# A change to a kernel

A Trainium2 kernel in raw Bass. Each change is traced through the code before it is run; then its result is given, and at the end why.

## The inputs

From the reference program:

~~~python
D_MODEL = 1024
BATCH = 1
SEQ = 512
DEPTH = 2
N_HEADS = 16
HEAD_DIM = 64
A_HEADS = 8
B_HEADS = 8
MOBA_BLOCK = 256
MOBA_TOPK = 3
MOBA_Q_CHUNK = 64
IDX_HEADS = 16
IDX_DIM = 64
DSA_TOPK_MAX = 256
DSA_Q_CHUNK = 128
DILATED_PATTERNS = ((128, 1), (512, 4), (2048, 16))
REL_BUCKETS = 32
REL_MAX_DIST = 128
D_FF = 2816
CONV_WIDTH = 3
RMS_EPS = 1e-6
DEPTH_2 = 1
CTX_LEN = 256
GRID_W = 64
BRANCH_WIDTH = 512
N_BRANCH = 3
A_KV_HEADS = 2
WINDOW = 128
B_KV_HEADS = 2
C_HEADS = 4
C_DK = 128
C_DV = 128
CHUNK = 64
BLOCK = 128
CONV_W = 3
ROPE_THETA = 10000.0
AXIS_ROPE_DIM = HEAD_DIM // 2
N_MOD = 6
EPS = 1e-6
NEG_BIG = -1e30
PROJ_SIZES = (A_HEADS * HEAD_DIM, A_KV_HEADS * HEAD_DIM, A_KV_HEADS * HEAD_DIM,
              B_HEADS * HEAD_DIM, B_KV_HEADS * HEAD_DIM, B_KV_HEADS * HEAD_DIM,
              C_HEADS * C_DK, C_HEADS * C_DK, C_HEADS * C_DK, C_HEADS * C_DV, C_HEADS * C_DV,
              N_BRANCH * D_MODEL)
PROJ_WIDTH = sum(PROJ_SIZES)
def setup_inputs(seed=0):
    out = dict(first_inputs(seed))
    for name, value in second_inputs(seed + 1).items():
        if name != "x":
            out[name + "_2"] = value
    return out
def setup_inputs(seed=0):
    import zlib
    import numpy as np
    out = dict(_drawn_inputs(seed))
    spreads = {}
    factors = {'idx_k_norm': 4.696,
     'attn_norm': 2.96,
     'final_norm': 2.809,
     'ctx_2': 4.4,
     'b_mod_2': 2.826,
     'norm_mix_2': 7.284,
     'norm_ffn_2': 9.971,
     'sink_a_2': 8.0,
     'qn_b_2': 8.0,
     'kn_b_2': 8.0,
     'gn_c_2': 8.0,
     'b_dw_2': 23.633}
    for name, (base, spread) in spreads.items():
        noise = np.random.default_rng([zlib.crc32(name.encode()), seed]).standard_normal(out[name].shape)
        drawn = base * np.exp(spread * noise) if base else spread * noise
        out[name] = jnp.asarray(drawn.astype(out[name].dtype))
    for name, factor in factors.items():
        out[name] = (out[name] * factor).astype(out[name].dtype)
    return out
~~~

## The kernel

This version passes the check below. Parts that the changes do not touch are left out, as marked.

~~~python
import math
from contextlib import ExitStack
import numpy as np
import concourse.bass as bass
from concourse import mybir
F = mybir.dt.float32
R = mybir.dt.float32r
U8 = mybir.dt.uint8
ALU = mybir.AluOpType
ACT = mybir.ActivationFunctionType
AX = mybir.AxisListType
S = 512
D = 1024
KD = 8
DFF = 2816
HALF = 11
# ... lines 17 to 23 left out
N_SLOT = HALF * 128
# ... lines 25 to 47 left out
        for half in range(2):
# ... lines 49 to 83 left out
    def up(self, step, by=1):
        self.n += by
        self.value[step] = self.n
        return self.sem, by
    def at(self, step):
        return self.sem, 0 if self.counting else self.value[step]
# ... lines 90 to 97 left out
        self.do, self.seen = do, {}
    def wait_ge(self, sem, value):
        if self.seen.get(id(sem), 0) < value:
            self.do.wait_ge(sem, value)
            self.seen[id(sem)] = value
# ... lines 103 to 106 left out
def build_in(nc, t, out, ctx):
    signals = []
    def signal(name):
        signals.append(Signal(ctx.enter_context(nc.semaphore(name))))
        return signals[-1]
# ... lines 112 to 125 left out
    psum = ctx.enter_context(nc.psum_tensor("psum", [128, 4096], F))
    ps = [psum[:, i * 1024:i * 1024 + 1024] for i in range(4)]
    bank = [psum[:, i * 512:i * 512 + 512] for i in range(8)]
# ... lines 129 to 136 left out
    XT = sb("XT", [128, KD, S])
    hH = sb("hH", [128, KD, S], R)
    hL = sb("hL", [128, KD, S], R)
    NR, NH = 3, 3
    ring_at = top[0]
    rawb = [sb(f"raw{i}", [128, N_SLOT]) for i in range(NR)]
    wHb = [sb(f"wH{i}", [128, N_SLOT], R) for i in range(NH)]
    wLb = [sb(f"wL{i}", [128, N_SLOT], R) for i in range(NH)]
# ... lines 145 to 147 left out
    modT = sb("modT", [128, 48, 2])
    sc1 = sb("sc1", [128, 64])
    sq = [sb(f"sq{i}", [128, S]) for i in range(2)]
    rs = sb("rs", [128, S])
# ... lines 152 to 179 left out
    gH = sb("gH", [128, HALF, S], R)
    gL = sb("gL", [128, HALF, S], R)
# ... lines 182 to 194 left out
    wHx, wLx = [[sb(f"w{x}x{i}", [128, D], R, at=mark1 + HALF * S * 4 + 6144 + 4096 * (2 * i + (x == "L")))
                 for i in range(2)] for x in "HL"]
# ... lines 197 to 212 left out
    nothing = sb("nothing", [128, 1])
# ... lines 214 to 256 left out
    mH = sb("mH", [128, KD, S], R)
    mLs = [sb(f"mL{k}", [128, S], R) for k in range(7)] + [sb("mL7", [128, S], R, at=hc_at + 8192)]
# ... lines 259 to 271 left out
    def M(name, a=0, b=None):
        lo, hi = SM[name]
        return sm[:, lo + a:(hi if b is None else lo + b)]
# ... lines 275 to 279 left out
    d_ctx, d_band, d_dec, d_lm, d_out = (signal(f"d_{x}") for x in ("ctx", "band", "dec", "lm", "out"))
    d_rope, d_park, d_back = several("d_rope", 2), signal("d_park"), several("d_back", 4)
    w_hi, w_lo, gemm = signal("w_hi"), signal("w_lo"), signal("gemm")
    ev_a, ev_v = signal("ev_a"), signal("ev_v")
    eps_s, x_s, sq_s, ss_v, ss_p, tot = (signal(x) for x in ("eps_s", "x_s", "sq_s", "ss_v", "ss_p", "tot"))
    rs_ln, rs_s, hf_s, hh_s, hs_s, hl_v, hl_p = (
        signal(x) for x in ("rs_ln", "rs_s", "hf_s", "hh_s", "hs_s", "hl_v", "hl_p"))
    tab, tab_v = signal("tab"), signal("tab_v")
    ik_sq, ik_mm, ik_ln, ik_rs, ik_k, ik_t, ik_w = (
        signal(x) for x in ("ik_sq", "ik_mm", "ik_ln", "ik_rs", "ik_k", "ik_t", "ik_w"))
    sc_mm, sc_rl, sc_acc, tk_s = signal("sc_mm"), signal("sc_rl"), signal("sc_acc"), signal("tk_s")
    vt_mm, vt_c = signal("vt_mm"), signal("vt_c")
    at_b = signal("at_b")
    at_s, at_bz, at_i, at_m, at_x, at_r, at_p, at_t, at_c, at_pv, at_fh, at_low = (
        signal("at_" + x) for x in ("s", "bz", "i", "m", "x", "r", "p", "t", "c", "pv", "fh", "low"))
    ah_p = signal("ah_p")
    up_s, rt_mm, rt_c = signal("up_s"), signal("rt_mm"), signal("rt_c")
    cv_a, cv_v, sg_a, sg_p, gh_s, gl_s = (signal(x) for x in ("cv_a", "cv_v", "sg_a", "sg_p", "gh_s", "gl_s"))
    sg2, sgv = signal("sg2"), signal("sgv")
    d_c, mo_c, mo_v = several("d_c", 2), signal("mo_c"), signal("mo_v")
    bl, rr_mm, rr_a = signal("bl"), signal("rr_mm"), signal("rr_a")
    rp_mm, rp_u, rp_c, rp_d = (signal(x) for x in ("rp_mm", "rp_u", "rp_c", "rp_d"))
    hn_s, hn_mm, hn_ln, hn_rs, hn_x = (signal(x) for x in ("hn_s", "hn_mm", "hn_ln", "hn_rs", "hn_x"))
    t6_mm, t6_c = signal("t6_mm"), signal("t6_c")
    g_k, g_fa, g_fv, g_fe, g_lt, g_lh, g_ll = (signal("g_" + x) for x in ("k", "fa", "fv", "fe", "lt", "lh", "ll"))
    g_kt, g_cu, g_e, g_kd, g_dc, g_E, g_kv, g_st = (
# ... lines 306 to 312 stand in the diff
    units = weight_units()
    at = {u: n for n, u in enumerate(units)}
    def size(n):
        name = units[n][0]
        return KTS[name], (16 if name == "wi" else 128)
    apart = {at["up2", 22]: 0, at["up2", 1]: 1}
    def flat_of(buf, n):
        kt, nc_ = size(n)
        if n in apart and buf is wHb:
            return wHx[apart[n]][:]
        if n in apart and buf is wLb:
            return wLx[apart[n]][:]
        return buf[n % 3][:, :kt * nc_]
    def tiles_of(buf, n):
        return flat_of(buf, n).rearrange("p (k c) -> p k c", k=size(n)[0])
    def low_at(n):
        return w_lo.at(n)
    def sp_raw(sp, n):
        if n < len(units):
            if n >= NR:
                sp.wait_ge(*low_at(n - NR))
            sp.do.dma_start(flat_of(rawb, n), t[units[n][0]][units[n][1]]).then_inc(*d_raw[n % NR].up(n, 16))
    def ac_high(ac, n):
        if n < len(units):
            ac.wait_ge(*d_raw[n % NR].at(n))
            if n in apart:
                ac.wait_ge(*gemm.at(at["wout", 0]))
            elif n >= NH:
                ac.wait_ge(*gemm.at(n - NH))
            ac.do.activation(flat_of(wHb, n), flat_of(rawb, n), ACT.Copy).then_inc(*w_hi.up(n))
# ... lines 343 to 347 left out
    def pe_steps(pe, n, parts, group):
        H, L, kt = tiles_of(wHb, n), tiles_of(wLb, n), size(n)[0]
        pe.wait_ge(*low_at(n))
        for k in range(kt):
# ... lines 352 to 356 left out
            if k == kt - 1:
                ins.then_inc(*gemm.up(n))
# ... lines 359 to 363 left out
    def tiles(z):
        return lambda k: z[:, k, :]
    def norm_ready(pe, z, split):
        def ready(k):
            pe.wait_ge(*hl_v.at((z, k, 1) if z == "ffn2" else (z, k)))
        return tiles(split[0]), tiles(split[1]), ready
    def h_part(pe, z, o):
        high, low, ready = norm_ready(pe, z, (hH, hL))
        return high, low, o, ready
    def c_part(pe, o):
        high, low, ready = norm_ready(pe, "ctx", (hcH, hcL))
        return high, low, o, ready
# ... lines 376 to 380 left out
    def add_square(lane, own, z, k, n):
# ... lines 382 to 384 left out
        lane.do.tensor_tensor(ssum[:, :n], ssum[:, :n], sq[k % 2][:, :n], ALU.add).then_inc(*own.up((z, k)))
    def pe_total(pe, z, n):
        pe.wait_ge(*(ss_v if z == "attn0" else ss_p).at((z, 5)))
        pe.do.matmul(bank[7][:, :n], C("ones"), ssum[:, :n], start=True, stop=False)
        pe.wait_ge(*sq_s.at((z, 6)))
        pe.do.matmul(bank[7][:, :n], C("ones"), sq[0][:, :n], start=False, stop=False)
        pe.wait_ge(*sq_s.at((z, 7)))
        pe.do.matmul(bank[7][:, :n], C("ones"), sq[1][:, :n], start=False, stop=True).then_inc(*tot.up(z))
    def ac_scale(ac, z, n, to=rs):
        ac.wait_ge(*tot.at(z))
        ac.wait_ge(*eps_s.at(0))
        ac.do.activation(to[:, :n], bank[7][:, :n], ACT.Ln, scale=1.0 / D,
# ... lines 397 to 402 stand in the diff
        ac.wait_ge(*ss_p.at((z, k - 2)))
        ac.do.activation(sq[k % 2][:, tokens(t)], xt(k)[:, tokens(t)], ACT.Square).then_inc(*sq_s.up((z, k, t)))
# ... lines 405 to 410 stand in the diff
        if k == 7:
            ins.then_inc(*tot.up((z, t)))
    def ac_half_scale(ac, z, t):
        ac.wait_ge(*tot.at((z, t)))
        ac.wait_ge(*eps_s.at(0))
        ac.do.activation(rs[:, tokens(t)], bank[7][:, tokens(t)], ACT.Ln, scale=1.0 / D,
# ... lines 417 to 422 stand in the diff
        ve.do.scalar_tensor_tensor(hf[k % 2][:, tokens(t)], xt(k)[:, tokens(t)], gf[:, k:k + 1], rs[:, tokens(t)], ALU.mult,
                                   ALU.mult).then_inc(*hf_s.up(("ffn2", k, t)))
    def ac_half_high(ac, k, t):
        ac.wait_ge(*hf_s.at(("ffn2", k, t)))
        ac.do.activation(hH[:, k, tokens(t)], hf[k % 2][:, tokens(t)], ACT.Identity,
                         bias=shift_f(k)).then_inc(*hh_s.up(("ffn2", k, t)))
    def ve_half_low(ve, k, t):
        ve.wait_ge(*hh_s.at(("ffn2", k, t)))
        ve.do.scalar_tensor_tensor(hL[:, k, tokens(t)], hf[k % 2][:, tokens(t)], shift_f(k),
                                   hH[:, k, tokens(t)].bitcast(F), ALU.add, ALU.subtract).then_inc(*hl_v.up(("ffn2", k, t)))
    def ac_gain(ac, z, k):
        ac.do.activation(hH[:, k, :], xt(k), ACT.Identity, scale=M(z, k, k + 1)).then_inc(*hh_s.up((z, k)))
    def ve_gain(ve, z, k):
        ve.wait_ge(*hh_s.at((z, k)))
        ve.do.scalar_tensor_tensor(hL[:, k, :], xt(k), M(z, k, k + 1), hH[:, k, :].bitcast(F), ALU.mult,
                                   ALU.subtract).then_inc(*hl_v.up((z, k)))
    def pe_factor(pe, layer):
        pe.wait_ge(*rs_s.at(f"attn{layer}"))
        for i in range(4):
            ins = pe.do.transpose(bank[7][:, i * 16:i * 16 + 16], rs[0:16, i * 128:i * 128 + 128],
# ... lines 443 to 449 left out
    def xt(k):
        return XT[:, k, :]
    def sp_begin(sp):
        def x_tiles(i):
            sp.do.dma_start(XT[:, 2 * i:2 * i + 2, :], t["xT"][:, 2 * i:2 * i + 2, :]).then_inc(*d_x[i].up(0, 16))
# ... lines 455 to 502 left out
    def ve_table(ve):
        ve.wait_ge(*tab.at(0))
        ve.wait_ge(*d_mrow.at(0))
        ve.do.tensor_tensor(mrow[:, 0:512], bank[4][0:32, :], mrow[:, 0:512], ALU.add).then_inc(*tab_v.up(0))
        ve.do.tensor_tensor(mrow[:, 512:TOEP], bank[5][0:32, 0:TOEP - 512], mrow[:, 512:TOEP],
                            ALU.add).then_inc(*tab_v.up(1))
    class Unit:
        def __init__(self, layer, u, name, index, kind, c, half=0):
# ... lines 511 to 533 left out
    def layer_order(a):
        if a.layer == 1:
            out_ = [("ticks", 24)]
            per = [(3, 3)] * 28 + [(2, 2)] * 6 + [(0, 0)]
            last = 8 + 32
        else:
# ... lines 540 to 543 left out
            last = 2 + 32
# ... lines 545 to 563 left out
    def pe_fill(pe, layer):
# ... lines 565 to 569 left out
        def mixed(half):
            def ready(k):
                pe.wait_ge(*at_low.at((attn[layer].key, 4 * half + k)))
            return lambda k: mixH[:, 4 * half + k, :], lambda k: mixL[:, 4 * half + k, :], ready
        for x in fill[layer]:
# ... lines 575 to 578 left out
            if x.kind == "wo":
                high, low, ready = mixed(x.half)
                part = (high, low, x.bank, ready)
            else:
                part = h_part(pe, f"attn{layer}", x.bank[0:16, :] if x.kind == "wi" else x.bank)
# ... lines 584 to 598 left out
    def ac_fill(ac, layer):
        def turn(x):
# ... lines 601 to 604 left out
            for b in range(4):
                ins = ac.do.activation(vR[:, x.c % 3, b, :], x.bank[:, b * 128:b * 128 + 128], ACT.Identity,
                                       scale=rsT[:, b, 0:1])
# ... lines 608 to 748 left out
    def ac_index(ac, n):
# ... lines 750 to 753 left out
        ac.do.activation(rl[:, n % 2, :, :W], ps[2 + n % 2].rearrange("p (u n) -> p u n", u=2)[:, :, :W], ACT.Relu,
                         scale=0.125).then_inc(*sc_rl.up(n))
# ... lines 756 to 1112 left out
    def x_before(key, m):
        mix = {"dn0": ("wo0", 1), "dn1": ("wo1", 1), "dn2": "wout"}
        if key == "wout":
            return d_back[m // 2].at(0)
        if key[1]:
            return x_s.at(((key[0], 0), m))
        if key[0] == "wo0":
            return d_x[m // 2].at(0)
        return x_s.at(((("dn0", 1) if key[0] == "wo1" else mix[key[0]]), m))
    def ve_add(ve, key, m, b, n):
        ve.wait_ge(*gemm.at(n))
        ve.wait_ge(*x_before(key, m))
        ve.do.tensor_tensor(xt(m), b, xt(m), ALU.add).then_inc(*x_s.up((key, m)))
# ... lines 1126 to 1139 left out
    def ve_mods(ve, layer, these):
        for u in these:
            W_ = mbuf[u % 4]
            ve.wait_ge(*d_mod[u % 4].at(u))
            for r_ in range(mod_rows(u)):
                ve.wait_ge(*mo_c.at((layer, r_)))
                last = r_ == mod_rows(u) - 1
                if not last and u:
                    ve.wait_ge(*mo_v.at((u - 1, 0)))
                ve.do.tensor_tensor_reduce(W_[:] if last else mjunk[:], W_[:], cbc[r_][:], 1.0, M("bmod", u, u + 1),
                                           ALU.mult, ALU.add, modT[:, u, r_:r_ + 1]).then_inc(*mo_v.up((u, r_)))
# ... lines 1151 to 1169 left out
    def ffn_free(lane, layer):
        if layer == 0:
            lane.wait_ge(*gemm.at(at["wo0", 15]))
# ... lines 1173 to 1175 left out
        elif layer == 1:
            lane.wait_ge(*gemm.at(at["wo1", 15]))
            lane.wait_ge(*at_pv.at(("C1", 7)))
            lane.wait_ge(*at_low.at(("C1", 7)))
        else:
            lane.wait_ge(*gemm.at(at["wout", 7]))
            lane.wait_ge(*m_l.at(7))
            lane.wait_ge(*x_s.at(("wout", 7)))
    def pe_ffn(pe, layer):
        up, down, z = f"up{layer}", f"dn{layer}", normed[layer]
# ... lines 1186 to 1189 left out
        for half in range(2):
            for j in range(HALF):
                n = half * HALF + j
                for what, u, b in (("v", n, j % 2), ("g", 22 + n, 2 + j % 2)):
                    if layer == 2 and (n, what) in first_units:
                        continue
                    read = cv_v if layer == 2 else up_s
# ... lines 1197 to 1200 left out
                    elif layer == 2:
                        pe.wait_ge(*x_s.at(("wout", 7)))
                    elif what == "v":
                        pe.wait_ge(*at_m.at((attn[layer].key, 31, 1)))
                    else:
                        pe.wait_ge(*x_s.at(((f"wo{layer}", 1), 7)))
                    pe_unit(pe, at[up, u], h_part(pe, z, bank[b]))
                    if layer < 2 and n == 0 and what == "v":
                        pe_total(pe, z, S)
# ... lines 1210 to 1215 stand in the diff
                    pe.wait_ge(*x_s.at(((down, 0), (6, 7, 5)[m])))
                else:
                    pe.wait_ge(*(x_s.at(("wout", (6, 7, 5)[m])) if layer == 2 else at_low.at((attn[layer].key, 7))))
                steps = pe_steps(pe, at[down, half * 8 + m], [(tiles(gH), tiles(gL), bank[4 + m % 3], ready)], 1)
                if m == 0:
# ... lines 1221 to 1227 left out
                    pe_end_sums(pe)
                if m:
                    for x in (first, steps) if m == 1 else (steps,):
                        for _ in x:
                            pass
# ... lines 1233 to 1238 stand in the diff
        pe.do.matmul(bank[7], C("ones"), ssum[:], start=True, stop=False)
        pe.wait_ge(*sq_s.at(("end1", 6)))
        pe.do.matmul(bank[7], C("ones"), sq[0][:], start=False, stop=False)
        pe.wait_ge(*x_s.at((("dn1", 1), 5)))
# ... lines 1243 to 1252 left out
    def pe_first_units(pe):
        pe.wait_ge(*m_v.at((7, 2)))
        ns = [(at["up2", n if what == "v" else 22 + n], b) for (n, what), b in first_units.items()]
        def part(b, t):
            return (lambda k: hH[:, k, tokens(t)], lambda k: hL[:, k, tokens(t)], bank[b][:, tokens(t)],
                    lambda k: pe.wait_ge(*hl_v.at(("ffn2", k, t))))
        for n, _ in ns:
            pe.wait_ge(*low_at(n))
        for k in range(KD):
            for n, b in ns:
                pe_tile(pe, n, part(b, 0), k)
# ... lines 1264 to 1271 left out
    def ac_ffn(ac, layer):
        up, down, z = f"up{layer}", f"dn{layer}", normed[layer]
# ... lines 1274 to 1277 left out
        else:
            ac_half_scale(ac, z, 0)
            ac.wait_ge(*x_s.at(("wout", 6)))
            ac_half_square(ac, z, 6, 1)
            for k in range(KD):
                ac_half_high(ac, k, 0)
                if k == 2:
                    ac.wait_ge(*x_s.at(("wout", 7)))
# ... lines 1286 to 1290 left out
        for half in range(2):
            for j in range(HALF):
                n = half * HALF + j
                q = j % 2
                for what, u, b, dst in (("v", n, q, cv), ("g", 22 + n, 2 + q, cg_)):
# ... lines 1296 to 1298 left out
                    else:
                        ac.wait_ge(*gemm.at(at[up, u]))
# ... lines 1301 to 1306 left out
                    ac.do.activation(dst[q][:], bank[b] if layer == 2 else scaled[what][:], ACT.Identity, scale=M(cw, j0 * 44 + u, j0 * 44 + u + 1),
                                     bias=M(cb, u, u + 1)).then_inc(*cv_a.up((layer, n, what)))
                ac.wait_ge(*cv_v.at((layer, n, "g")))
# ... lines 1310 to 1313 left out
                if half == 1:
                    ac.wait_ge(*gemm.at(at[down, 7]))
                ac.do.activation(gH[:, j, :], sg[q][:], ACT.Copy).then_inc(*gh_s.up((layer, n)))
# ... lines 1317 to 1320 left out
            if half == 1:
                ac.do.preload_act_table_set("natural_log")
            elif layer == 1:
                ac.wait_ge(*d_ctx.at(0))
                ac_last_total(ac, "ctx")
# ... lines 1326 to 1331 stand in the diff
                    ac_scale(ac, "ctx", CTX, rc)
                if half == 1:
                    ac.wait_ge(*x_s.at(((down, 1), m)))
                    if layer == 1:
                        gain = M("final", m, m + 1)
                        if m == 0:
                            ac.wait_ge(*cv_v.at((1, 21, "g")))
                            ac.do.activation(ssum_g[:], xt(m), ACT.Square, scale=gain).then_inc(*sg2.up(m))
                        else:
                            if m == 1:
                                ac.wait_ge(*cv_v.at((1, 21, "v")))
                            else:
                                ac.wait_ge(*sgv.at(m - 1))
                            ac.do.activation(hf[0][:], xt(m), ACT.Square, scale=gain).then_inc(*sg2.up(m))
                        if m == 7:
                            ac.wait_ge(*hl_v.at(("ctx", 7)))
                            ac.do.activation(sq_eps[:], xt(m), ACT.Square, scale=math.sqrt(EPS)).then_inc(*sg2.up("eps"))
                    if m == 0:
                        ac_last_total(ac, onward[layer])
                    if layer == 0:
                        ac.wait_ge(*gemm.at(at["up0", 43]))
                        ac_gain(ac, "attn1", m)
                    ac_square(ac, onward[layer], m, xt(m))
                    if m == 7:
                        ac_high(ac, at[down, 15] + 3)
# ... lines 1357 to 1362 left out
    def ve_ffn(ve, layer, scale=None):
        up, down, z = f"up{layer}", f"dn{layer}", normed[layer]
        cw = small[layer][0]
        taps = (TAPS2 if layer == 2 else TAPS1)[1:]
        if layer < 2:
            ffn_free(ve, layer)
            ve.wait_ge(*rs_s.at(z))
        else:
            ve.wait_ge(*m_p.at((7, 2)))
            for t in range(2):
                ve.wait_ge(*rs_s.at((z, t)))
# ... lines 1374 to 1379 left out
                ve_half_low(ve, KD - 1, t)
        for half in range(2):
            for j in range(HALF):
                n = half * HALF + j
                q = j % 2
                for what, u, b, dst in (("v", n, q, cv), ("g", 22 + n, 2 + q, cg_)):
                    d, of_ = dst[q], bank[b]
                    if layer < 2:
                        of_ = scaled[what]
                        ve.wait_ge(*gemm.at(at[up, u]))
                        if n:
                            ve.wait_ge(*cv_v.at((layer, n - 1, what)))
                        ve.do.tensor_tensor(of_[:], bank[b], rs[:], ALU.mult).then_inc(*up_s.up((layer, n, what)))
                    ve_low(ve, at[up, u] + 3)
                    ve.wait_ge(*cv_a.at((layer, n, what)))
                    for i, (off, tap) in enumerate(taps):
                        w_ = M(cw, tap * 44 + u, tap * 44 + u + 1)
                        to, of = (d[:, off:], of_[:, :S - off]) if off > 0 else (d[:, :S + off], of_[:, -off:])
                        if i:
                            ve.wait_ge(*cv_v.at((layer, n, what, 0)))
                        ve.do.scalar_tensor_tensor(to, of, w_, to, ALU.mult, ALU.add).then_inc(
                            *cv_v.up((layer, n, what) if i else (layer, n, what, 0)))
                if layer < 2:
# ... lines 1403 to 1408 stand in the diff
                    ve_add(ve, (down, half), m, bank[4 + m % 3], n)
                else:
                    ve.wait_ge(*gemm.at(n))
                    ve.wait_ge(*x_before((down, half), m))
                    ve.do.scalar_tensor_tensor(xt(m), bank[4 + m % 3], scale(m), xt(m), ALU.mult,
                                               ALU.add).then_inc(*x_s.up(((down, half), m)))
                if not (layer == 1 and half == 1 and m == 7):
                    ve_low(ve, n + 3)
                if half == 1 and layer == 1 and 0 < m < 7:
# ... lines 1418 to 1420 left out
                    ve.do.tensor_tensor(ssum_g[:], ssum_g[:], hf[0][:], ALU.add).then_inc(*sgv.up(m))
# ... lines 1422 to 1425 left out
                if half == 1 and layer == 1 and m == 6:
                    ve.wait_ge(*sgv.at(6))
                    ve.wait_ge(*ss_p.at(("end1", 5)))
                    ve.do.scalar_tensor_tensor(ssum_g[:], ssum[:], EPS, ssum_g[:], ALU.mult, ALU.add).then_inc(*sgv.up("sum"))
                    ve.wait_ge(*sgv.at("sum"))
                    ve.wait_ge(*sq_s.at(("end1", 6)))
                    ve.do.scalar_tensor_tensor(ssum_g[:], sq[0][:], EPS, ssum_g[:], ALU.mult, ALU.add).then_inc(*sgv.up("eps"))
# ... lines 1433 to 1436 left out
    def ve_context(ve, m):
        if m == 0:
            ffn1_hidden_done(ve)
            ve.wait_ge(*mod_last(23))
            ve.do.scalar_tensor_tensor(gc, modT[:, 8:16, 1], 1.0, M("mix2"), ALU.add, ALU.mult).then_inc(*bl.up("gc"))
            ve.wait_ge(*bl.at("gc"))
            ve.wait_ge(*rs_s.at("ctx"))
# ... lines 1444 to 1452 left out
    def po_ffn(po, layer):
        if layer == 2:
            po.wait_ge(*hl_v.at(("ffn2", KD - 1, 1)))
        else:
            ffn_free(po, layer)
        for half in range(2):
            for j in range(HALF):
                n, q = half * HALF + j, j % 2
                po.wait_ge(*sg_a.at((layer, n)))
                po.wait_ge(*cv_v.at((layer, n, "v")))
# ... lines 1463 to 1471 left out
    def sp_ffn(sp, layer):
        up, down = f"up{layer}", f"dn{layer}"
# ... lines 1474 to 1480 left out
        for half in range(2):
# ... lines 1482 to 1491 left out
    def ffn0_done(lane):
        lane.wait_ge(*gemm.at(at["dn0", 15]))
        lane.wait_ge(*gl_s.at((0, 1, HALF - 1)))
        lane.wait_ge(*x_s.at((("dn0", 1), 7)))
# ... lines 1496 to 1499 left out
    def ready_x(ve, key):
        return lambda k: ve.wait_ge(*x_s.at((key, k)))
    def ffn1_done(lane):
        lane.wait_ge(*gemm.at(at["dn1", 15]))
# ... lines 1504 to 1544 left out
    def po_rope(po, key):
# ... lines 1546 to 1550 left out
        po.do.tensor_tensor(dst, dst, rope_temp(key)[:], ALU.add).then_inc(*rp_d.up(key))
    def head_rows(key):
        if key == "kx":
            return ktmp[1], S, M("kn"), hsq[key], hrs[key], bank[2]
        if key == "kc":
            return bkT[:, S:], CTX, M("kn"), hsq[key], hrs[key], bank[3][:, :CTX]
# ... lines 1557 to 1566 left out
    def ac_head_log(ac, key):
        _, _, _, _, factor, b = head_rows(key)
        ac.wait_ge(*hn_mm.at(key))
        ac.do.activation(factor, b, ACT.Ln, scale=1.0 / 64, bias=eps_t[:, 0:1]).then_inc(*hn_ln.up(key))
    def ac_head_factor(ac, key):
        factor = head_rows(key)[4]
        ac.wait_ge(*hn_ln.at(key))
        ac.do.activation(factor, factor, ACT.Exp, scale=-0.5).then_inc(*hn_rs.up(key))
    def ve_head(ve, key):
        src, _, gain, _, factor, _ = head_rows(key)
        ve.wait_ge(*hn_rs.at(key))
        ve.wait_ge(*bl.at("qn"))
# ... lines 1579 to 1589 stand in the diff
            ins.then_inc(*tell)
    def pe_turn6(pe, key, src, b0, b1):
        for c in range(6):
            ins = pe.do.transpose(b128((b0, b1)[c // 3], c % 3), src[:, c * 128:c * 128 + 128], ident)
        ins.then_inc(*t6_mm.up(key))
# ... lines 1595 to 1598 left out
    def pe_block2(pe):
        ns = [unit2(*x) for x in front2]
        pe.wait_ge(*up_s.at((1, 21, "g")))
        for i, n in enumerate(ns):
            pe.wait_ge(*low_at(n))
            if i == 2:
                pe.wait_ge(*x_s.at((("dn1", 1), 7)))
            for k in range(KD):
                pe_tile(pe, n, c_part(pe, bank[2 * i + 1][:, :CTX]), k)
            if i == 0:
                pe_last_sums(pe)
        for slot in range(KD + 4):
            for i, n in enumerate(ns):
                if 0 <= slot - 2 * i < KD:
                    k = slot - 2 * i
                    pe_tile(pe, n, h_part(pe, "mix2", bank[2 * i]), k, k == KD - 1)
        pe.wait_ge(*ev_a.at((ns[0], "ctx")))
        for k, _ in enumerate(pe_steps(pe, unit2("v", 1, 0), [h_part(pe, "mix2", bank[0]), c_part(pe, bank[1][:, :CTX])], 1)):
# ... lines 1617 to 1619 left out
            elif k == 4:
                pe.wait_ge(*ev_a.at((ns[2], "ctx")))
# ... lines 1622 to 1631 left out
        for k, _ in enumerate(pe_steps(pe, unit2("q", 0, 1), [h_part(pe, "mix2", bank[0])], 1)):
            if k == 6:
                pe.wait_ge(*hn_ln.at("kc"))
                pe_rope(pe, ("q", 0, 0))
        pe.wait_ge(*hn_ln.at("kx"))
# ... lines 1637 to 1646 left out
    def ac_evict2(ac, kind, g, c):
        n = unit2(kind, g, c)
        b = {("k", 0): 0, ("v", 0): 2, ("k", 1): 4, ("v", 1): 0}[kind, g]
        ac.wait_ge(*gemm.at(n))
# ... lines 1651 to 1656 left out
    def ac_query(ac, g, c, b):
        n = unit2("q", g, c)
        ac.wait_ge(*gemm.at(n))
# ... lines 1660 to 1662 left out
        ac.do.activation(qtmp[c], bank[b], ACT.Copy, scale=(-0.125, 1.0)[g]).then_inc(*ev_a.up(n))
    def ac_block2(ac):
# ... lines 1665 to 1668 left out
        ac.do.activation(rr[:], bank[6], ACT.Ln, scale=1.0 / D, bias=sc1[:, 56:57]).then_inc(*rr_a.up(0))
        ac.wait_ge(*rr_a.at(0))
        ac.do.activation(rr[:], rr[:], ACT.Exp, scale=-0.5).then_inc(*rr_a.up(1))
# ... lines 1672 to 1696 left out
        ve.do.scalar_tensor_tensor(gf, modT[:, 32:40, 0], 1.0, M("ffn2"), ALU.add, ALU.mult).then_inc(*bl.up("gf"))
        ve.do.tensor_scalar(sc1[:, 32:33], M("qn"), -0.125, None, ALU.mult).then_inc(*bl.up("qn"))
        ve.wait_ge(*bl.at("gm"))
        ve.do.tensor_tensor(sc1[:, 48:56], gm, M("final"), ALU.mult).then_inc(*bl.up("gmf"))
# ... lines 1701 to 1740 left out
            ve.do.scalar_tensor_tensor(xt(k), xt(k), M("final", k, k + 1), rs[:], ALU.mult,
                                       ALU.mult).then_inc(*x_s.up(("fin1", k)))
    def po_block2(po):
        ffn1_done(po)
        for key in ropes2:
# ... lines 1746 to 1856 left out
        return ev_a.at(n if what in "qsg" else (n, "ctx"))
# ... lines 1858 to 2138 left out
    def ve_recurrence(ve, gens):
        g_begin(ve)
        scored = None
        for x in order_g:
# ... lines 2143 to 2172 left out
            elif what == "state":
# ... lines 2174 to 2181 left out
                ve.do.scalar_tensor_tensor(state(d, s0), state(d, s0), f6[:, d, second:second + 1], b128(3, second - 4),
                                           ALU.mult, ALU.add).then_inc(*g_st.up((h, d, 1)))
                for i, c in enumerate(((0, 1, 2), (3, 2, 1))[d]):
                    to = c + (1, -1)[d]
                    ve.wait_ge(*g_st.at((h, d, 1 + i)))
                    ve.do.scalar_tensor_tensor(state(d, to), state(d, c), f6[:, d, c:c + 1], b128(2, c),
                                               ALU.mult, ALU.add).then_inc(*g_st.up((h, d, 2 + i)))
# ... lines 2189 to 2216 left out
    def po_recurrence(po):
        g_begin(po)
        for x in order_g:
# ... lines 2220 to 2222 left out
            elif what == "zi":
# ... lines 2224 to 2226 left out
                po.do.tensor_tensor(Z[0], in_blocks(kcc[0][:, 0:S]), in_blocks(kcc[1][:, 0:S]), ALU.add).then_inc(*g_zi.up(h))
# ... lines 2228 to 2245 left out
    def pe_merge(pe):
        for n, (m, br) in enumerate(MERGE):
            z = n % 2
            def ready(k, br=br):
# ... lines 2250 to 2259 left out
            pe_unit(pe, at["wbr", 8 * br + m], (lambda k, br=br: yH(4 * br + k),
                                                lambda k, br=br: yL[:, 4 * br + k, :], bank[6 + z], ready))
            if n == 0:
                pe_tail(pe, 3)
        for m in range(6):
            if m >= 3:
                pe.wait_ge(*x_s.at(("wout", m - 3)))
# ... lines 2267 to 2289 stand in the diff
            ac_split(ac, c)
        ac_tail(ac, 3)
        for n, (m, br) in enumerate(MERGE):
            z = n % 2
# ... lines 2294 to 2296 left out
            if n >= N_EARLY:
                ac_high(ac, at[gate_unit(n)] + 3)
                ac.wait_ge(*gemm.at(at[gate_unit(n)]))
# ... lines 2300 to 2305 left out
            if br == 2:
                ac.wait_ge(*m_p.at((m, 2)))
                ac.do.activation(mH[:, m, :], acc[m % 2][:], ACT.Copy).then_inc(*m_h.up(m))
        ac.do.preload_act_table_set("natural_log")
        for m in range(6):
            ac_high(ac, at["wout", m] + 3)
            ac.wait_ge(*x_s.at(("wout", m)))
# ... lines 2313 to 2315 left out
        for m in (6, 7):
            ac_high(ac, at["wout", m] + 3)
            ac.wait_ge(*x_s.at(("wout", m, 0)))
            ac_half_square(ac, "ffn2", m, 0)
    def ve_merge(ve):
# ... lines 2321 to 2324 left out
        for n, (m, br) in enumerate(MERGE):
# ... lines 2326 to 2331 left out
            ve.wait_ge(*gemm.at(at["wbr", 8 * br + m]))
            ve.wait_ge(*m_g.at((m, br)))
            if br == 0:
                if m >= 2:
                    ve.wait_ge(*m_h.at(m - 2))
                    ve.wait_ge(*m_l.at(m - 2))
# ... lines 2338 to 2345 left out
        for m in range(6):
            n = at["wout", m]
            ve.wait_ge(*gemm.at(n))
            ve.wait_ge(*x_before("wout", m))
            ve.do.scalar_tensor_tensor(xt(m), bank[4 + m % 3], modT[:, 16 + m, 0:1], xt(m), ALU.mult,
                                       ALU.add).then_inc(*x_s.up(("wout", m)))
            ve_low(ve, n + 3)
        ve_wout_half(ve, 6, 0)
        ve_low(ve, at["wout", 6] + 3)
# ... lines 2355 to 2367 stand in the diff
            j = m % 2
            if br:
                po.wait_ge(*m_v.at((m, br)))
                if br == 2:
                    po.wait_ge(*m_p.at((m, 1)))
                po.do.tensor_tensor(acc[j][:], acc[j][:], tmp[n % 2][:], ALU.add).then_inc(*m_p.up((m, br)))
            if br == 2:
# ... lines 2375 to 2378 left out
                po.do.tensor_tensor(mLs[m][:], acc[j][:], mH[:, m, :].bitcast(F), ALU.subtract).then_inc(*m_l.up(m))
        for m in range(6):
            po_squares(po, "ffn2", m)
    def sp_merge(sp):
        for n, (m, br) in enumerate(MERGE):
# ... lines 2384 to 2386 left out
            if n >= 10 and n % 2 == 0 and n < 18:
# ... lines 2388 to 2390 left out
                sp.do.dma_start(XT[:, 2 * i:2 * i + 2, :], t["park"][:, 2 * i:2 * i + 2, :]).then_inc(*d_back[i].up(0, 16))
        sp_units(sp, "wout", 0, 8)
    def shift_f(k):
        return modT[:, 24 + k, 0:1]
    def tensor_program(pe):
# ... lines 2396 to 2398 left out
        pe_ffn(pe, 1)
        pe_block2(pe)
        gens = {}
        beside(pe_wide(pe), lambda: ticks(gens, pe_heads, pe, 0, 1))
# ... lines 2403 to 2409 stand in the diff
        ac_ffn(ac, 0)
        ac_second(ac)
        follow(C1, ac_fill(ac, 1), ac_pairs(ac, C1))
        ac_ffn(ac, 1)
        ac_block2(ac)
        gens = {}
        beside(ac_wide(ac), lambda: ticks(gens, ac_heads, ac, 0, 1))
# ... lines 2417 to 2423 stand in the diff
        ve_ffn(ve, 0)
        follow(C1, ve_fill(ve, 1), ve_pairs(ve, C1, ve_toeplitz(ve, C1)))
        ve_ffn(ve, 1)
        ve_block2(ve)
        ve.do.memset(nothing[:], 0.0).then_inc(*bl.up("nothing"))
        ve.wait_ge(*bl.at("nothing"))
        gens = {}
        beside(ve_wide(ve), lambda: ticks(gens, ve_heads, ve, 0, 1))
# ... lines 2432 to 2442 stand in the diff
            po_squares(po, "ffn0", m)
        po_ffn(po, 0)
        for m in range(8):
            po_squares(po, "ffn1", m)
# ... lines 2447 to 2451 left out
    def sync_program(sp):
# ... lines 2453 to 2456 left out
        sp_ffn(sp, 1)
        sp_block2(sp)
        for n, _ in fill_units(0)[:-3]:
            sp_raw(sp, n + 6)
# ... lines 2461 to 2470 stand in the diff
        s.n = 0
        s.counting = False
    blk = ctx.enter_context(nc.Block())
    @blk.sync
# ... lines 2475 to 2509 left out
        up = tt_ >= mid
# ... lines 2511 to 2541 left out
def pack(w, kt=None):
# ... lines 2543 to 2609 left out
~~~

## The check

Each version is built for the chip and then run in the instruction-level simulator with its race detector on. The run must end, and the outputs must be finite and agree with the reference within bounds. A version can fail by a data race, a semaphore race, a deadlock, NaN or inf, wrong values, a read of memory that it has not written, or a refusal by the build. The simulator fills memory that was never written with NaN and refuses most reads of bytes that still belong to an earlier tile.

## Change 1, to the kernel above

~~~diff
--- before.py
+++ after.py
@@ -306,7 +306,7 @@
         signal("g_" + x) for x in ("kt", "cu", "e", "kd", "dc", "E", "kv", "st"))
     g_zi, g_zm, g_cp, g_qa, g_w1, g_w2, g_pm, g_o = (
         signal("g_" + x) for x in ("zi", "zm", "cp", "qa", "w1", "w2", "pm", "o"))
-    wo_a = signal("wo_a")
+    half_a = signal("half_a")
     g_ty, g_tz = signal("g_ty"), signal("g_tz")
     y_h, y_lv, y_lp, m_g, m_v, m_p, m_h, m_l, fin_s = (
         signal(x) for x in ("y_h", "y_lv", "y_lp", "m_g", "m_v", "m_p", "m_h", "m_l", "fin_s"))
@@ -397,6 +397,7 @@
                          bias=eps_t[:, 0:1]).then_inc(*rs_ln.up(z))
         ac.wait_ge(*rs_ln.at(z))
         ac.do.activation(to[:, :n], to[:, :n], ACT.Exp, scale=-0.5).then_inc(*rs_s.up(z))
+    tile_banks = {(6, 0): 4, (7, 0): 5, (6, 1): 6, (7, 1): 3}
     def tokens(t):
         return slice(256 * t, 256 * t + 256)
     def ac_half_square(ac, z, k, t):
@@ -405,6 +406,8 @@
     def pe_half_total(pe, z, k, t):
         if k == 6:
             pe.wait_ge(*ss_p.at((z, 5)))
+            if t:
+                pe.wait_ge(*rs_ln.at((z, 0)))
             pe.do.matmul(bank[7][:, tokens(t)], C("ones"), ssum[:, tokens(t)], start=True, stop=False)
         pe.wait_ge(*sq_s.at((z, k, t)))
         ins = pe.do.matmul(bank[7][:, tokens(t)], C("ones"), sq[k % 2][:, tokens(t)], start=False, stop=k == 7)
@@ -417,6 +420,33 @@
                          bias=eps_t[:, 0:1]).then_inc(*rs_ln.up((z, t)))
         ac.wait_ge(*rs_ln.at((z, t)))
         ac.do.activation(rs[:, tokens(t)], rs[:, tokens(t)], ACT.Exp, scale=-0.5).then_inc(*rs_s.up((z, t)))
+    def pe_last_tiles(pe, z, key, ns, high, low, ready, free):
+        for t in range(2):
+            for m in (6, 7):
+                n = ns[m - 6]
+                if t == 0:
+                    pe.wait_ge(*low_at(n))
+                    pe.wait_ge(*x_s.at((key, m - 3)))
+                elif m == 6:
+                    pe.wait_ge(*x_s.at((key, 5)))
+                    pe_half_total(pe, z, 6, 0)
+                else:
+                    free()
+                part = (lambda k, t=t: high(k)[:, tokens(t)], lambda k, t=t: low(k)[:, tokens(t)],
+                        bank[tile_banks[m, t]][:, tokens(t)], ready)
+                last = size(n)[0] - 1
+                for k in range(last + 1):
+                    pe_tile(pe, n, part, k, t == 1 and k == last, half_a.up((key, m)) if t == 0 and k == last else None)
+                    if (t, m, k) == (1, 6, 4):
+                        pe_half_total(pe, z, 7, 0)
+                    elif (t, m, k) == (1, 7, 8):
+                        pe_half_total(pe, z, 6, 1)
+    def ve_half_tile(ve, key, n, m, t, scale):
+        ve.wait_ge(*(gemm.at(n) if t else half_a.at((key, m))))
+        ve.wait_ge(*x_before(key, m))
+        x_ = xt(m)[:, tokens(t)]
+        ve.do.scalar_tensor_tensor(x_, bank[tile_banks[m, t]][:, tokens(t)], scale, x_, ALU.mult,
+                                   ALU.add).then_inc(*x_s.up((key, m) if t else (key, m, 0)))
     def ve_half_norm(ve, k, t):
         if k >= 2:
             ve.wait_ge(*hl_v.at(("ffn2", k - 2, t)))
@@ -1210,6 +1240,8 @@
             def ready(k, half=half):
                 pe.wait_ge(*gl_s.at((layer, half, k)))
             for m in range(8):
+                if layer == 2 and half == 1 and m >= 6:
+                    continue
                 if m >= 3:
                     pe.wait_ge(*x_s.at(((down, half), m - 3)))
                 elif half == 1:
@@ -1233,6 +1265,10 @@
                 if layer == 1 and half == 0 and m == 4:
                     pe.wait_ge(*rs_ln.at("ffn1"))
                     pe_total(pe, "ctx", CTX)
+        if layer == 2:
+            pe_last_tiles(pe, "final", (down, 1), (at[down, 14], at[down, 15]), tiles(gH), tiles(gL), ready,
+                          lambda: pe.wait_ge(*cv_v.at((2, 20, "g"))))
+            pe_half_total(pe, "final", 7, 1)
     def pe_end_sums(pe):
         pe.wait_ge(*rs_ln.at("ctx"))
         pe.wait_ge(*ss_p.at(("end1", 5)))
@@ -1326,6 +1362,10 @@
                 for k in range(KD):
                     ac_square(ac, "ctx", k, ctxT[:, k, :])
             for m in range(8):
+                if layer == 2 and half == 1 and m >= 6:
+                    ac.wait_ge(*x_s.at(((down, 1), m, 0)))
+                    ac_half_square(ac, "final", m, 0)
+                    continue
                 if half == 0 or m < 7:
                     ac_high(ac, at[down, half * 8 + m] + 3)
                 if half == 0 and layer == 1 and m == 4:
@@ -1403,6 +1443,9 @@
                     ve_mods(ve, layer, mod_units(layer, half, j))
             for m in range(8):
                 n = at[down, half * 8 + m]
+                if layer == 2 and half == 1 and m >= 6:
+                    ve_half_tile(ve, (down, 1), n, m, 0, scale(m))
+                    continue
                 if half == 1 and layer == 0 and m:
                     ve_gain(ve, "attn1", m - 1)
                 if scale is None:
@@ -1579,11 +1622,11 @@
         ve.do.scalar_tensor_tensor(src, src, gain, factor, ALU.mult, ALU.mult).then_inc(*hn_x.up(key))
     def pe_tile(pe, n, part, k, last=False, tell=None):
         high, low, o, ready = part
-        H, L = tiles_of(wHb, n), tiles_of(wLb, n)
+        H, L, kt = tiles_of(wHb, n), tiles_of(wLb, n), size(n)[0]
         ready(k)
         pe.do.matmul(o, H[:, k, :], high(k), start=k == 0, stop=False)
         pe.do.matmul(o, H[:, k, :], low(k), start=False, stop=False)
-        ins = pe.do.matmul(o, L[:, k, :], high(k), start=False, stop=k == KD - 1)
+        ins = pe.do.matmul(o, L[:, k, :], high(k), start=False, stop=k == kt - 1)
         if last:
             ins.then_inc(*gemm.up(n))
         elif tell:
@@ -2267,23 +2310,8 @@
             elif m == 2:
                 pe.wait_ge(*m_v.at((6, 2)))
             pe_unit(pe, at["wout", m], (tiles(mH), lambda k: mLs[k][:], bank[4 + m % 3], lambda k: pe.wait_ge(*m_l.at(k))))
-        for t in range(2):
-            for m in (6, 7):
-                n = at["wout", m]
-                if t == 0:
-                    pe.wait_ge(*low_at(n))
-                    pe.wait_ge(*x_s.at(("wout", m - 3)))
-                elif m == 6:
-                    pe.wait_ge(*x_s.at(("wout", 5)))
-                    pe_half_total(pe, "ffn2", 6, 0)
-                else:
-                    pe.wait_ge(*hn_ln.at(("t", 3)))
-                part = (lambda k, t=t: mH[:, k, tokens(t)], lambda k, t=t: mLs[k][:, tokens(t)],
-                        bank[wout_banks[m, t]][:, tokens(t)], lambda k: pe.wait_ge(*m_l.at(k)))
-                for k in range(KD):
-                    pe_tile(pe, n, part, k, t == 1 and k == KD - 1, wo_a.up(m) if t == 0 and k == KD - 1 else None)
-                    if (t, m, k) == (1, 6, 4):
-                        pe_half_total(pe, "ffn2", 7, 0)
+        pe_last_tiles(pe, "ffn2", "wout", (at["wout", 6], at["wout", 7]), tiles(mH), lambda k: mLs[k][:],
+                      lambda k: pe.wait_ge(*m_l.at(k)), lambda: pe.wait_ge(*hn_ln.at(("t", 3))))
     def ac_merge(ac):
         ac_tail_square(ac, 3)
         for c in range(8, 11):
@@ -2355,13 +2383,8 @@
         ve_wout_half(ve, 7, 0)
         ve_low(ve, at["wout", 7] + 3)
         ve_wout_half(ve, 6, 1)
-    wout_banks = {(6, 0): 4, (7, 0): 5, (6, 1): 6, (7, 1): 3}
     def ve_wout_half(ve, m, t):
-        ve.wait_ge(*(gemm.at(at["wout", m]) if t else wo_a.at(m)))
-        ve.wait_ge(*x_before("wout", m))
-        x_ = xt(m)[:, tokens(t)]
-        ve.do.scalar_tensor_tensor(x_, bank[wout_banks[m, t]][:, tokens(t)], modT[:, 16 + m, 0:1], x_, ALU.mult,
-                                   ALU.add).then_inc(*x_s.up(("wout", m) if t else ("wout", m, 0)))
+        ve_half_tile(ve, "wout", at["wout", m], m, t, modT[:, 16 + m, 0:1])
     def po_merge(po):
         po_tail(po, 3)
         for n, (m, br) in enumerate(MERGE):
@@ -2403,7 +2426,6 @@
         pe_recurrence(pe, gens)
         pe_merge(pe)
         pe_ffn(pe, 2)
-        pe_total(pe, "final", S)
     def scalar_program(ac):
         ac_begin(ac)
         follow(E0, ac_fill(ac, 0), ac_pairs(ac, E0), lambda n: ac_index(ac, n))
@@ -2417,7 +2439,12 @@
         ac_recurrence(ac, gens)
         ac_merge(ac)
         ac_ffn(ac, 2)
-        ac_scale(ac, "final", S)
+        ac_half_scale(ac, "final", 0)
+        ac.do.preload_act_table_set("natural_log")
+        for m in (6, 7):
+            ac.wait_ge(*x_s.at((("dn2", 1), m)))
+            ac_half_square(ac, "final", m, 1)
+        ac_half_scale(ac, "final", 1)
     def vector_program(ve):
         ve_begin(ve)
         follow(E0, ve_fill(ve, 0), ve_pairs(ve, E0, ve_toeplitz(ve, E0)), lambda n: ve_index(ve, n), ve_keep(ve))
@@ -2432,11 +2459,16 @@
         ve_recurrence(ve, gens)
         ve_merge(ve)
         ve_ffn(ve, 2, lambda m: modT[:, 40 + m, 0:1])
-        ve.wait_ge(*rs_s.at("final"))
-        for k in range(KD):
-            ve.wait_ge(*x_s.at((("dn2", 1), k)))
-            ve.do.scalar_tensor_tensor(xt(k), xt(k), M("final2", k, k + 1), rs[:], ALU.mult,
-                                       ALU.mult).then_inc(*fin_s.up(k))
+        for t in range(2):
+            ve.wait_ge(*rs_s.at(("final", t)))
+            for k in range(KD):
+                x_ = xt(k)[:, tokens(t)]
+                ve.do.scalar_tensor_tensor(x_, x_, M("final2", k, k + 1), rs[:, tokens(t)], ALU.mult,
+                                           ALU.mult).then_inc(*fin_s.up((k, t)))
+                if t == 0 and k == 1:
+                    ve_half_tile(ve, ("dn2", 1), at["dn2", 14], 6, 1, modT[:, 46, 0:1])
+            if t == 0:
+                ve_half_tile(ve, ("dn2", 1), at["dn2", 15], 7, 1, modT[:, 47, 0:1])
     def pool_program(po):
         po_masked(po, E0)
         for m in range(8):
@@ -2461,10 +2493,13 @@
         sp_recurrence(sp)
         sp_merge(sp)
         sp_ffn(sp, 2)
+        for k in range(0, KD, 2):
+            sp.wait_ge(*fin_s.at((k + 1, 0)))
+            sp.do.dma_start(out[:, k:k + 2, tokens(0)], XT[:, k:k + 2, tokens(0)]).then_inc(*d_out.up((k, 0), 16))
         for k in range(KD):
-            sp.wait_ge(*fin_s.at(k))
-            sp.do.dma_start(out[:, k, :], xt(k)).then_inc(*d_out.up(k, 16))
-        sp.wait_ge(*d_out.at(KD - 1))
+            sp.wait_ge(*fin_s.at((k, 1)))
+            sp.do.dma_start(out[:, k, tokens(1)], xt(k)[:, tokens(1)]).then_inc(*d_out.up((k, 1), 16))
+        sp.wait_ge(*d_out.at((KD - 1, 1)))
     for program in (tensor_program, scalar_program, vector_program, pool_program, sync_program):
         program(Lane(Nothing()))
     for s in signals:
~~~

### Trace

1. Hunks in order.
 - Signals: `wo_a` becomes `half_a`.
 - `tile_banks` is added: banks 4, 5, 6, 3.
 - `pe_half_total` gains a wait on `rs_ln.at((z, 0))` for k=6, t=1 (bank 7).
 - `pe_last_tiles` and `ve_half_tile` are added: `half_a`, `gemm`, `x_s`, XT halves.
 - `pe_ffn`: layer 2, half 1 skips m=6, 7 and calls `pe_last_tiles`, then `pe_half_total(final,7,1)`.
 - `ac_ffn`: m=6, 7 become half squares.
 - `ve_ffn`: m=6, 7 become half tiles, t=0.
 - `pe_tile`: stop is set at `kt - 1`.
 - `pe_merge` and `ve_wout_half` go through the shared helpers.
 - `tensor_program` drops `pe_total("final")`; the scalar, vector and sync tails go by halves (rs, `fin_s`, `d_out`).

2. Merge refactor. With z="ffn2", ns=(wout 6, wout 7) and last=7, the order is (6,0), (7,0), (6,1), (7,1). The waits are `low_at`, `x_s` 3 and 4, `x_s` 5, then `hn_ln ("t",3)`, as in the removed loop. The added branch `(1, 7, 8)` is not reached because k ends at 7. `half_a.up((key, m))` gives the keys ("wout",6) and ("wout",7), and `ve_half_tile` waits on `half_a.at((key, m))` with key "wout". The scale stays modT[:,16+m]. This part is equivalent.

3. Does the added `rs_ln.at((z,0))` wait block ffn2? `ac_ffn` runs `ac_half_scale(ac, z, 0)` before `ac_half_square(ac, z, 6, 1)`. PE needs sq_s(ffn2,6,1) in the same call anyway, and ACT reaches that later than rs_ln(ffn2,0). The tot(ffn2,0) that ACT needs is posted at (1,6,4) of the merge. The call site for (6,1) is in left-out lines, but the new wait is implied by the wait that follows it, so it adds no cycle.

4. `pe_tile` stop flag. Other printed callers run `range(KD)` over front units, with kt 8. For down units, `steps` consumes HALF=11 hidden tiles of gH, and `ready(k)` reads `gl_s.at((layer, half, k))`, whose last index is HALF-1=10. KTS is left out, but w buffers of `HALF * 128` columns fit kt=11. With kt=11, start falls at k=0 and stop at k=10. After the loop, `ready` is the half=1 closure through its default argument.

5. Banks for dn2, half 1. m=0..5 use 4,5,6,4,5,6.
 - (6,0) takes bank 4 and waits x_s 3, the last reader of 4.
 - (7,0) takes bank 5 and waits x_s 4.
 - (6,1) takes bank 6 and waits x_s 5.
 - (7,1) takes bank 3. Is it free at `cv_v.at((2, 20, "g"))`? Half 1 has n=11..21, with g in bank 2+j%2. n=20 is j=9, bank 3; n=21 is j=10, bank 2. Layer 2 reads the bank by ACT (`bank[b] if layer == 2`) and by the VE taps; VE waits cv_a, then the first tap's key, before the final tap. So bank 3 has no later reader, and this closes.
 The Trainium skill (PSUM page) has two engines in one bank × quadrant collide even at disjoint columns. While VE reads bank 4 (6,0), PE is in 5, 6, 3 or 7. While VE reads 6 (6,1), PE is in 3 or 7. No pair meets.

6. Bank 7, where `first_mm` clears bits across the whole bank. Order: (final,6,0) has start=True on tokens 0; (7,0) at (1,6,4) ends that group; (6,1) at (1,7,8) has start=True on tokens 1. Half 0 is complete by then, so the cleared bits do no harm. Does ACT still read columns 0..255 when PE writes 256..511? `pe.wait_ge(*rs_ln.at((z, 0)))` follows the Ln that reads bank 7. That closes it. (7,1) comes after the tile, start=False, while ACT waits tot(final,1).

7. Deadlock walk.
 - PE (6,0): half_a 6. VE half tile 6 t=0 gives x_s((dn2,1),6,0). ACT squares into sq[0] tokens 0 after ss_p(final,4).
 - PE (7,0): half_a 7. VE, x_s(..,7,0), ACT square 7 after ss_p(final,5).
 - PE (1,6): pe_half_total 6,0 waits sq_s(final,6,0), available. At k=4 it waits sq_s(final,7,0), whose chain needs only half_a 7, already issued. It posts tot(final,0). k=10 posts gemm 14.
 - ACT: Ln, rs_ln(final,0), Exp, rs_s(final,0), then waits x_s((dn2,1),6).
 - VE: after rs_s(final,0), k=0, 1 finish tokens 0, then half tile (6,1) on gemm 14 posts x_s 6. ACT squares (6,1).
 - PE (1,7) k=8: rs_ln(final,0) and sq_s(final,6,1) both arrive. k=10 posts gemm 15.
 - VE finishes k=2..7 of t=0, then half tile (7,1), x_s 7. ACT squares (7,1), PE totals, ACT makes rs_s(final,1), VE runs t=1.
 No link points back.

8. Semaphore order. x_s is raised by VE: 5, (6,0), (7,0), 6, 7. gemm is raised by PE: 13, 14, 15. half_a is PE only, fin_s VE only, and sq_s, rs_ln and rs_s are ACT only at this point. The waited keys match the raised ones, including `((down, 1), m, 0)` against `(key, m, 0)` with key ("dn2",1).

9. sq and ssum. Could Pool still wait on the old key ("final",6)? Its calls for "final" and the body of po_squares are left out. `pe_total` adds sq 6 and 7 straight from sq[0], sq[1] and waits only ss_p 5, so Pool's sums end at 5; adding 6 or 7 would count them twice. The printed lines show no wait on ("final",6). The ACT overwrite of sq[0] tokens 0 waits ss_p 4, and sq[0] tokens 1 is a separate region. ssum is read again at (6,1), with no later writer.

10. XT and rs. The final loop drops `x_s.at((("dn2", 1), k))`. Is the same-engine read-after-write still guarded? The Trainium skill (VectorE page) says the DRAIN does not make it safe. For k=0..5 ACT waited `x_s.at(((down, 1), m))` before each square. For 6 and 7 tokens 0 it waited x_s(..,m,0). Both lie before rs_s(final,0). For tokens 1 of 6 and 7 ACT waited x_s(..,m) before rs_s(final,1). Guarded. Half tile (6,1) reads XT tokens 1 written in half 0, and x_before waits that key. The in-place write of tokens 0 follows all squares of tokens 0 through rs_s. ACT's write of rs tokens 1 is disjoint from VE's read of rs tokens 0. Scales modT 46 and 47 equal `40 + m`.

11. Skipped lines for m=6, 7: `ac_high` and `ve_low` at `at[down,14]+3` and `+15+3`. The unit order is left out, but nothing printed after dn2 consumes a weight, and both helpers guard on list length. m=4 still converts unit 15. The weights of 14 and 15 stay through t=1.

12. Output. Four DMAs of [128,2,256] and eight of [128,256] cover every element once. fin_s(k+1,0) covers both rows. VE writes tokens 1 while SP reads tokens 0: disjoint bytes. The twelve DMAs share d_out, and the DMA page warns that intermediate counts are unreliable. The only wait is at the last total, 12·16=192, which needs every DMA.

13. Act tables. The extra `preload_act_table_set` falls between Exp and Square. The Trainium skill says the compiler back end normally puts a load before every activation that needs one.

14. Weighing. No printed line yields a fault. The riskiest access is the start=True write of bank 7 tokens 1 while the first half's sum is being read, closed by the new rs_ln wait. The remaining doubt is Pool's hidden "final" calls and the hidden unit list. The forecast is a pass.

Verdict before the run: it passes the check (chance of passing: 87 in 100).

### Result

The version passed the check.

## Why change 1 passed

A near version failed with a data race:

~~~text
PsumBankConflict: PSUM bank conflict (core 0): PE WRITE(psum) and the earlier Activation READ(psum) both use PSUM bank 7, partitions 0-31, and nothing orders them: the earlier instruction is Activation instruction #1564 and engine PE is only synchronized with Activation instructions through #1563.
Prior Instruction I-21656 : ACT Activation wait:S[tot]>=9 out=[dt.float32@rs_67_set:[[512, 128], [1, 256]]] in=[dt.float32@psum_set+3584:[[4096, 128], [1, 256]], dt.float32@eps_t_70_set:[[1, 128], [1, 1]], 0.0009765625, 0] func=ActivationFunctionType.Ln  update:S[rs_ln]++1
[cut]
~~~

From that version to this one:

~~~diff
--- before.py
+++ after.py
@@ -407,4 +407,6 @@
         if k == 6:
             pe.wait_ge(*ss_p.at((z, 5)))
+            if t:
+                pe.wait_ge(*rs_ln.at((z, 0)))
             pe.do.matmul(bank[7][:, tokens(t)], C("ones"), ssum[:, tokens(t)], start=True, stop=False)
         pe.wait_ge(*sq_s.at((z, k, t)))
~~~

The easiest place to break was bank 7, which holds both halves of the final sum of squares. In `pe_last_tiles`, at `(1, 7, 8)`, PE calls `pe_half_total(pe, z, 6, 1)`. Its first matmul into tokens 1 is issued before the wait on `sq_s.at((z, k, t))`. Without another wait, ACT may still be in the Ln that reads tokens 0 of the same bank.

The near version lacks only `pe.wait_ge(*rs_ln.at((z, 0)))` under `if t:`. Its message names a PE write and Activation #1564. That is the Ln with input `psum_set+3584` = 7·512, count 256, so the first half of bank 7. PE was synchronized only through #1563, likely the square for k=7, t=0. The message does not name the PE instruction or say "final". The final (6,1) call is likely, since the kernel before the change made the ffn2 call without this wait and passed; the ffn2 call site itself is left out.

Disjoint columns do not help. The rule comes from the message and from the Trainium skill's PSUM page: two engines must not meet in one bank × quadrant. In this version the Ln's own `rs_ln` increment orders it before the write. The new start=True clears bits of tokens 0 too, but that group is already complete, so no sum is lost.

The trace in hindsight. The forecast was right. Step 6 decided it: it asked whether ACT still reads columns 0..255 when PE writes 256..511, and closed it with the `rs_ln` wait, the very line the near version lacks. Step 3 rightly found that this wait adds no cycle.

Step 11 says "both helpers guard on list length"; only `ac_high` prints `if n < len(units)`, and the body of `ve_low` is left out, so that half was a guess. Step 9 rested on the left-out body of `po_squares`, and step 4 on the left-out KTS. The recount of 12·16 = 192 in step 12 holds. The pass settles the doubts about Pool's final sums and the unit list for the simulator only; no chip run is shown.

To carry over. When a reduction in one PSUM bank is split into column halves so that the second starts while another engine reads the first, check that the first matmul of the second half waits for that read, and that the first half's accumulation is complete before start=True.
